# A change to a kernel

A Trainium2 kernel in Tile. Each change is traced through the code before it is run; then its result is given, and at the end why.

## The inputs

From the reference program:

~~~python
D_MODEL = 1024
BATCH = 1
SEQ = 1024
DEPTH = 1
EPS = 1e-6
HG_HEADS = 8
HG_DK = 128
HG_DV = D_MODEL // HG_HEADS
HG_KW = HG_HEADS * HG_DK
HG_VW = HG_HEADS * HG_DV
HG_CHUNK = 32
CONV_WIDTH = D_MODEL
CONV_K = 31
IN_SIZES = (HG_KW, HG_KW, HG_VW, HG_VW, CONV_WIDTH, CONV_WIDTH, D_MODEL, D_MODEL)
IN_SPLITS = tuple(int(s) for s in np.cumsum(IN_SIZES)[:-1])
N_IN = sum(IN_SIZES)
PEER_HEADS = 8
PEER_NKEYS = 128
PEER_EXPERTS = PEER_NKEYS * PEER_NKEYS
PEER_DQ = 256
PEER_TOPK = 16
PEER_BLOCK = 128
kernel_name = 'hybrid_hgrn2_conformer_peer_adaln'
_drawn_inputs = setup_inputs
def setup_inputs(seed: int = 0) -> dict:
    key = jax.random.key(seed)
    ks = jax.random.split(key, 24)
    L = DEPTH
    def nrm(k, shape, scale):
        return jax.random.normal(k, shape, jnp.float32) * scale
    return {
        'x': nrm(ks[0], (BATCH, SEQ, D_MODEL), 1.0),
        'c': nrm(ks[1], (BATCH, D_MODEL), 1.0),
        'ada_w': nrm(ks[2], (L, D_MODEL, 6 * D_MODEL), 0.5 * D_MODEL ** -0.5),
        'ada_b': nrm(ks[3], (L, 6 * D_MODEL), 0.02),
        'norm1_g': 1.0 + nrm(ks[4], (L, D_MODEL), 0.02),
        'w_in': nrm(ks[5], (L, D_MODEL, N_IN), D_MODEL ** -0.5),
        'lb_logits': nrm(ks[6], (L + 1, HG_KW), 0.5),
        'hg_norm_g': 1.0 + nrm(ks[7], (L, HG_VW), 0.02),
        'w_a': nrm(ks[8], (L, HG_VW, D_MODEL), HG_VW ** -0.5),
        'conv_w': nrm(ks[9], (L, CONV_K, CONV_WIDTH), CONV_K ** -0.5),
        'conv_b': nrm(ks[10], (L, CONV_WIDTH), 0.02),
        'conv_ln_g': 1.0 + nrm(ks[11], (L, CONV_WIDTH), 0.02),
        'conv_ln_b': nrm(ks[12], (L, CONV_WIDTH), 0.02),
        'w_b': nrm(ks[13], (L, CONV_WIDTH, D_MODEL), CONV_WIDTH ** -0.5),
        'w_out': nrm(ks[14], (L, D_MODEL, D_MODEL), D_MODEL ** -0.5),
        'norm2_g': 1.0 + nrm(ks[15], (L, D_MODEL), 0.02),
        'peer_wq': nrm(ks[16], (L, D_MODEL, PEER_HEADS * PEER_DQ), D_MODEL ** -0.5),
        'peer_keys': nrm(ks[17], (L, PEER_HEADS, 2, PEER_NKEYS, PEER_DQ // 2), (PEER_DQ // 2) ** -0.5),
        'peer_u': nrm(ks[18], (L, PEER_EXPERTS, D_MODEL), D_MODEL ** -0.5),
        'peer_v': nrm(ks[19], (L, PEER_EXPERTS, D_MODEL), PEER_HEADS ** -0.5),
        'final_g': 1.0 + nrm(ks[20], (D_MODEL,), 0.02),
    }
def setup_inputs(seed=0):
    import zlib
    import numpy as np
    out = dict(_drawn_inputs(seed))
    spreads = {}
    factors = {'ada_b': 3.433,
     'norm1_g': 8.0,
     'hg_norm_g': 22.152,
     'conv_b': 64.0,
     'conv_ln_g': 64.0,
     'conv_ln_b': 64.0,
     'norm2_g': 52.561,
     'final_g': 8.098}
    for name, (base, spread) in spreads.items():
        noise = np.random.default_rng([zlib.crc32(name.encode()), seed]).standard_normal(out[name].shape)
        drawn = base * np.exp(spread * noise) if base else spread * noise
        out[name] = jnp.asarray(drawn.astype(out[name].dtype))
    for name, factor in factors.items():
        out[name] = (out[name] * factor).astype(out[name].dtype)
    return out
~~~

## The kernel

This version passes the check below. Parts that the changes do not touch are left out, as marked.

~~~python
from collections import deque
from contextlib import ExitStack
import numpy as np
import concourse.bass as bass
from concourse import mybir
F32 = mybir.dt.float32
F32R = mybir.dt.float32r
BF16 = mybir.dt.bfloat16
I32 = mybir.dt.int32
U32 = mybir.dt.uint32
AF = mybir.ActivationFunctionType
OP = mybir.AluOpType
AX = mybir.AxisListType
PSUM = bass.MemoryType.PSUM
P = 128
S = 1024
D = 1024
KB = D // P
EPS = 1e-6
TAPS = 31
HALO = TAPS - 1
HEADS = 8
TOPK = 16
NKEYS = 128
T = 512
NB = T // P
CHUNKS = S // T
PASSES = [([0, 1, 2], 3), ([4, 5, 6], 2)]
WIDE = 3
DENSE = [b for bs, nu in PASSES for b in bs[:nu]]
MIXED = [b for bs, nu in PASSES for b in bs[nu:]]
GATHERED = [3, 7]
IGRP = 8
TG = 16
LAG = 2
AHEAD = 2
RATE_PICK = 0.6
RATE_GATHER = 0.2
HASTE = 1.05
LATER = 300
SOONER = 300
REC_BUFS = 2
NORM_RATE = 0.5
NORM_AT = 1
REC_RATE = 2.5
GL_BUFS = 4
BEATS = 2
GAT_BUFS = 3
GAT_MORE = 3
VRAW = 3
TAP_RATE = 0.9
ADA_RATE = 0.15
ROWS = [TOPK // (a + 1) for a in range(TOPK)]
NCAND = sum(ROWS)
LEVELS = [64, 32, 16, 8, 4, 2]
NEG = -3.0e38
LBMIN = 2.0 ** -63
SEL = 4
def bcast_row(ap, n):
    return bass.AP(tensor=ap.tensor, offset=ap.offset, ap=[[0, P], [1, n]])
class Side:
    def __init__(self):
        self.jobs = []
    def start(self, gen, rate):
        self.jobs.append([gen, rate, 0.0, 0])
        return self.jobs[-1]
    def tick(self, tc=None, later=0):
        if tc:
            tc.cur_priority += later
        for job in list(self.jobs):
            job[2] += job[1]
            while job[2] >= 1:
                job[2] -= 1
                job[3] += 1
                if next(job[0], self) is self:
                    self.jobs.remove(job)
                    break
        if tc:
            tc.cur_priority -= later
    def drain(self, n=None):
        while self.jobs and n != 0:
            for _ in self.jobs.pop(0)[0]:
                pass
            n = n and n - 1
    def until(self, ready):
        while not ready():
            for job in list(self.jobs):
                next(job[0], None)
def layer_kernel(tc, a, out):
    def tile_pool(name, bufs, **kw):
        return tc.tile_pool(name=name, bufs=bufs, reuse_waits="tile", **kw)
    nc = tc.nc
    side, rec, norm = Side(), Side(), Side()
    taps, due = deque(), [0.0]
    def work_taps(n):
        while n and taps:
            f, *args = taps.popleft()
            f(*args)
            n -= 1
    beats, seen = deque(maxlen=BEATS), [0]
    def tick():
        code = nc.cur_bb.bb.instructions
        n = len(code)
        for i in range(n - 1, seen[0] - 1, -1):
            if code[i].engine == mybir.EngineType.DVE:
                beats.append(code[i].name)
                break
        side.tick(tc, LATER)
        if len(beats) == BEATS:
            for ins in code[n:]:
                if ins.engine == mybir.EngineType.DVE:
                    tc.add_manual_dep(ins, beats[0], mybir.DependencyInfo(
                        mybir.DependencyClass.NoSync, mybir.DependencyReason.DATA), reason="pace")
        rec.tick(tc, -SOONER)
        norm.tick(tc, -SOONER)
        due[0] = min(due[0] + TAP_RATE, 2.0)
        work_taps(int(due[0]))
        due[0] -= int(due[0])
        seen[0] = len(code)
    ctx = ExitStack()
    with ctx:
        def pool(name, bufs, space=None, right=False):
            kw = {"space": space} if space else {}
            if right:
                kw["side"] = "right"
            return ctx.enter_context(tile_pool(name=name, bufs=bufs, **kw))
        const = pool("const", 1)
        dram = pool("dram", 1, bass.MemoryType.DRAM)
        small = pool("small", 2)
        ctx_gps = ctx.enter_context(ExitStack())
        spare = [ctx_gps.enter_context(tile_pool(name="gps", bufs=1, space=PSUM, side="right"))]
        turn = [0, 0]
        def bank():
            turn[0] += 1
            return spare[turn[0] % len(spare)].tile([P, 4, P], F32, name="gps")
        def cload(name, shape, dt=F32, where=const):
            t = where.tile(shape, dt, name=name)
            nc.sync.dma_start(t, a[name])
            return t
# ... lines 140 to 145 left out
        lmask = const.tile([P, len(LEVELS) + 1, 64], mybir.dt.int8, name="lmask8")
        with tile_pool(name="mask", bufs=1) as mp:
            nc.vector.tensor_copy(lmask, cload("lmask", [P, len(LEVELS) + 1, 64], I32, mp))
        meanw = const.tile([P, P], F32, name="meanw")
        nc.vector.memset(meanw, 1.0 / D)
        state = const.tile([P, HEADS, P], F32, name="state")
        nc.vector.memset(state, 0.0)
        def rstd_of(ssq, n, scale, tag):
            m = small.tile([P, n], F32, name=tag + "m")
            nc.vector.tensor_scalar(m, ssq, scale, EPS, op0=OP.mult, op1=OP.add)
            t = small.tile([P, n], F32, name=tag + "t")
            r = small.tile([P, n], F32, name=tag + "r")
# ... lines 158 to 166 left out
        lb = const.tile([P, KB], F32, name="lb")
        lbc = const.tile([P, KB], F32, name="lbc")
        lmx = small.tile([P, KB], F32, name="lmx")
        le = small.tile([P, 2, KB], F32, name="le")
# ... lines 171 to 179 left out
        rows = dram.tile([8, D], F32, name="rows")
        SH1, A1, G1, SH2, A2, G2 = range(6)
        def ada(js, cols=None):
            with tile_pool(name="ada", bufs=2, side="right") as ap_:
                cT = cload("cT", [P, KB], where=ap_)
                cs = ap_.tile([P, KB], F32, name="cs", bufs=1)
                nc.scalar.activation(cs, cT, AF.Sigmoid)
                nc.vector.tensor_mul(cs, cs, cT)
                csb = ap_.tile([P, KB, P], F32, name="csb", bufs=1)
                nc.vector.tensor_copy(csb, cs[:, :, None].to_broadcast([P, KB, P]))
                for j in js:
                    v, hf = divmod(j, 2)
                    hs = slice(512 * hf, 512 * hf + 512)
                    b = ap_.tile([P, 512], F32, name="adab")
                    nc.sync.dma_start(b, bcast_row(a["ada_b"][512 * j:512 * j + 512], 512))
                    if v in (A1, A2):
                        g = ap_.tile([P, 512], F32, name="adag")
                        nc.sync.dma_start(g, bcast_row(a["norm1_g" if v == A1 else "norm2_g"][hs], 512))
                    ps = bank().rearrange("p x i -> p (x i)")
                    for kh in range(2):
                        w = ap_.tile([P, 4, 512], F32, name="adaw", bufs=3 if cols else 2)
                        nc.sync.dma_start(w, a["ada_w"][j][:, 4 * kh:4 * kh + 4])
                        for k in range(4):
                            nc.tensor.matmul(ps, csb[:, 4 * kh + k], w[:, k], start=kh + k == 0, stop=kh + k == 4)
                        yield
                    r = ap_.tile([P, 512], F32, name="adar")
                    nc.vector.tensor_add(r, ps, b)
                    if v in (A1, A2):
                        nc.vector.scalar_tensor_tensor(r, r, 1.0, g, op0=OP.add, op1=OP.mult)
                    if cols:
                        ps = bank()
                        for x in range(4):
                            nc.tensor.transpose(ps[:, x], r[:, P * x:P * x + P], ident)
                        nc.vector.tensor_copy(cols[v][:, 4 * hf:4 * hf + 4], ps[:, :, 0])
                    else:
                        nc.sync.dma_start(rows[v:v + 1, hs], r[0:1])
        def row(where, i, name, bufs=1):
            t = where.tile([P, D], F32, name=name, bufs=bufs)
            nc.sync.dma_start(t, bcast_row(rows[i], D))
            return t
        def split(hi, lo, src):
            nc.scalar.activation(hi, src, AF.Copy)
            nc.vector.tensor_sub(lo, src, hi.bitcast(F32))
        def transpose_split(pp, src, hi, lo, b):
            for k0 in range(0, KB, 4):
                ps = pp.tile([P, 4, P], F32, name="hps")
                for k in range(4):
                    nc.tensor.transpose(ps[:, k], src[:, P * (k0 + k):P * (k0 + k + 1)], ident)
                d = (slice(None), slice(k0, k0 + 4), slice(P * b, P * b + P))
                split(hi[d], lo[d], ps)
        h1d = dram.tile([S, D], F32, name="h1d")
        u2d = dram.tile([S, D], F32, name="u2d")
        mbd = dram.tile([P, KB, S], F32, name="mbd")
        sgd = dram.tile([P, KB, S], F32, name="sgd")
        cvd = dram.tile([P, KB, S], F32, name="cvd")
        ogd = dram.tile([P, KB, S], F32, name="ogd")
        u2s = dram.tile([len(PASSES), 2, P, KB, P * WIDE], F32, name="u2s")
        wd = dram.tile([S // TG, P, NKEYS, TG], F32, name="wd")
        GQ, GF, GI, GG, GCA, GCB, GGA, GGB = range(8)
        class Mm:
            def __init__(self, mc, plan):
                self.wp = mc.enter_context(tile_pool(name="wp", bufs=4))
                self.acc = mc.enter_context(tile_pool(name="acc", bufs=3, space=PSUM))
                self.hps = mc.enter_context(tile_pool(name="hps", bufs=3, space=PSUM))
                spare.append(mc.enter_context(tile_pool(name="gpx", bufs=1, space=PSUM)))
                mc.callback(spare.pop)
                self.plan = deque(plan)
                self.ready = deque()
                self.ahead = False
            def prepare(self):
                if self.plan:
# ... lines 251 to 253 left out
                    for k in range(2):
                        raw = self.wp.tile([P, 4, 256], F32, name="raw", bufs=2)
                        nc.sync.dma_start(raw, a[name][i][:, 4 * k:4 * k + 4])
                        hi = self.wp.tile([P, 4, 256], F32R, name="whi")
                        lo = self.wp.tile([P, 4, 256], F32R, name="wlo")
                        split(hi, lo, raw)
                        r.append((hi, lo))
                    self.ready.append((name, i, r))
                    tc.cur_priority += SOONER
            def weights(self, name, i):
                if not self.ready:
                    self.prepare()
                n, j, r = self.ready.popleft()
                assert (n, j) == (name, i)
                self.ahead = not self.ready
                return r
            def mm3(self, ps, l, r, step):
                for k in range(KB):
                    nc.tensor.matmul(ps, l(0, k), r(0, k), start=k == 0, stop=False)
                    nc.tensor.matmul(ps, l(0, k), r(1, k), start=False, stop=False)
                    nc.tensor.matmul(ps, l(1, k), r(0, k), start=False, stop=k == KB - 1)
                    if k % step == step - 1:
                        tick()
                if self.ahead:
                    self.ahead = False
                    self.prepare()
            def feat(self, w, m, act):
                s = slice(P * m, P * m + P)
                ps = self.acc.tile([P, T], F32, name="acc")
                self.mm3(ps, lambda i, k: w[k // 4][i][:, k % 4, s],
                         lambda i, k: act[i][k] if isinstance(act[i], list) else act[i][:, k], 2)
                return ps
            def tok(self, ws, bs, act):
                ps = self.acc.tile([P, 2, 256], F32, name="acc")
                for x, (w, b) in enumerate(zip(ws, bs)):
                    s = slice(P * b, P * b + P)
                    self.mm3(ps[:, x], lambda i, k: act[i][:, k, s], lambda i, k: w[k // 4][i][:, k % 4], 4)
                return ps
        def normed(M, where, raw):
            for b in range(S // P):
                xt = where.tile([P, D], F32, name="xt", bufs=2)
                nc.sync.dma_start(xt, a["x"][P * b:P * b + P])
                xn = where.tile([P, D], F32, name="xn", bufs=2)
                ssq = small.tile([P, 1], F32, name="ssq")
# ... lines 298 to 300 left out
                for k0 in range(0, KB, 4):
                    ps = M.hps.tile([P, 4, P], F32, name="hps")
# ... lines 303 to 305 left out
        def modulate(raw, u, cols):
            for c in range(CHUNKS):
                for k in range(KB):
                    t = raw[:, k, T * c:T * c + T]
                    nc.vector.tensor_scalar(t, t, cols[A1][:, k:k + 1], cols[SH1][:, k:k + 1],
                                            op0=OP.mult, op1=OP.add)
                    split(u[c][0][:, k], u[c][1][:, k], t)
        def gate(M, where, u, sec, g, dst):
            wg = M.weights("w_in", 4 * sec + g)
            sg = where.tile([P, 2, S], F32, name="sgo")
            for m in range(2):
                for c in range(CHUNKS):
                    nc.scalar.activation(sg[:, m, T * c:T * c + T], M.feat(wg, m, u[c]), AF.Sigmoid)
            nc.sync.dma_start(dst[:, 2 * g:2 * g + 2], sg)
        def conv_in(M, cp, u, g):
            wb = M.weights("w_in", 4 * GCB + g)
            sg = cp.tile([P, 2, S], F32, name="sg")
            for m in range(2):
                for c in range(CHUNKS):
                    nc.scalar.activation(sg[:, m, T * c:T * c + T], M.feat(wb, m, u[c]), AF.Sigmoid)
            wa = M.weights("w_in", 4 * GCA + g)
            for m in range(2):
                while len(taps) > TAPS * (GL_BUFS - 1):
                    work_taps(1)
                gl = cp.tile([P, HALO + S], F32, name="gl", bufs=GL_BUFS)
                nc.gpsimd.memset(gl[:, :HALO], 0.0)
                for c in range(CHUNKS):
                    ts = slice(T * c, T * c + T)
                    nc.vector.tensor_mul(gl[:, HALO + T * c:HALO + T * c + T], M.feat(wa, m, u[c]), sg[:, m, ts])
                ys = []
                for j in range(TAPS):
                    taps.append((tap, cp, gl, ys, 2 * g + m, j))
        def tap(cp, gl, ys, cb, j):
            if j == 0:
                ys.append(cp.tile([P, S], F32, name="y", bufs=2))
                nc.vector.tensor_scalar(ys[0], gl[:, :S], convw[:, cb, 0:1], vecs[:, 0, cb:cb + 1],
                                        op0=OP.mult, op1=OP.add)
            else:
                nc.vector.scalar_tensor_tensor(ys[0], gl[:, j:j + S], convw[:, cb, j:j + 1], ys[0],
                                               op0=OP.mult, op1=OP.add)
            if j == TAPS - 1:
                nc.sync.dma_start(cvd[:, cb], ys[0])
        def conv_norm(M, cp, c, ch):
            cv = []
            for k in range(KB):
                cv.append(cp.tile([P, T], F32, name="cv", bufs=KB + 1))
                nc.sync.dma_start(cv[k], cvd[:, k, T * c:T * c + T])
            ch += [], []
            yield
            ps = M.hps.tile([P, T], F32, name="hps")
            for k in range(KB):
                nc.tensor.matmul(ps, meanw, cv[k], start=k == 0, stop=k == KB - 1)
            mean = cp.tile([P, T], F32, name="mean")
            nc.scalar.activation(mean, ps, AF.Copy)
            yield
            ps = M.hps.tile([P, T], F32, name="hps")
            for k in range(KB):
                nc.vector.tensor_sub(cv[k], cv[k], mean)
                sq = cp.tile([P, T], F32, name="sq", bufs=2)
                nc.scalar.activation(sq, cv[k], AF.Square)
                nc.tensor.matmul(ps, meanw, sq, start=k == 0, stop=k == KB - 1)
                yield
            vv = cp.tile([P, T], F32, name="sq", bufs=2)
            nc.vector.tensor_scalar(vv, ps, EPS, None, op0=OP.add)
            rs = mean
            nc.scalar.activation(rs, vv, AF.Ln)
            nc.scalar.activation(rs, rs, AF.Exp, scale=-0.5)
            yield
            nc.vector.tensor_mul(vv, vv, rs)
            nc.vector.tensor_mul(vv, vv, rs)
            nc.vector.tensor_scalar(vv, vv, -0.5, 1.5, op0=OP.mult, op1=OP.add)
            nc.vector.tensor_mul(rs, rs, vv)
            for k in range(KB):
                y = cv[k]
                nc.vector.scalar_tensor_tensor(y, y, vecs[:, 1, k:k + 1], rs, op0=OP.mult, op1=OP.mult)
                sq = cp.tile([P, T], F32, name="sq", bufs=2)
                nc.scalar.activation(sq, y, AF.Sigmoid, bias=vecs[:, 2, k:k + 1])
                nc.vector.scalar_tensor_tensor(y, y, vecs[:, 2, k:k + 1], sq, op0=OP.add, op1=OP.mult)
                ch[0].append(cp.tile([P, T], F32R, name=f"chi{k}"))
                ch[1].append(cp.tile([P, T], F32R, name="cv", bufs=KB + 1))
                split(ch[0][k], ch[1][k], y)
                yield
        def conv_out(M, cp, c, ch):
            for g in range(4):
                wy = M.weights("w_b", g)
                for m in range(2):
                    d = mbd[:, 2 * g + m, T * c:T * c + T]
                    sg = cp.tile([P, T], F32, name="sgb")
                    nc.sync.dma_start(sg, d)
                    nc.vector.tensor_mul(sg, M.feat(wy, m, ch), sg)
                    nc.sync.dma_start(d, sg)
        def merge(M, where, c, mg):
            ts = slice(T * c, T * c + T)
            with tile_pool(name="mgt", bufs=2) as mt:
                og = ([mt.tile([P, T], F32R, name=f"oghi{k}", bufs=1) for k in range(KB)], [])
                raw = [mt.tile([P, T], F32, name="oglo", bufs=KB + 1) for _ in range(KB)]
                for k in range(KB):
                    nc.sync.dma_start(raw[k], ogd[:, k, ts])
                for k in range(KB):
                    og[1].append(mt.tile([P, T], F32R, name="oglo", bufs=KB + 1))
                    split(og[0][k], og[1][k], raw[k])
                for g in range(4):
                    wy = M.weights("w_a", g)
                    for m in range(2):
                        k = 2 * g + m
                        sg = mt.tile([P, T], F32, name="sg2")
                        nc.sync.dma_start(sg, sgd[:, k, ts])
                        mb = mt.tile([P, T], F32, name="mb")
# ... lines 414 to 417 left out
        def out_norm(M, c, mg, u2):
            with tile_pool(name="on", bufs=2) as mt:
                grow, arow, shrow = (row(mt, v, f"row{v}") for v in (G1, A2, SH2))
                h = mt.tile([P, NB, D], F32, name="h", bufs=1)
                ssq = [small.tile([P, 2], F32, name=f"ssq{b}") for b in range(NB)]
                last = None
                def turn(b, un):
                    transpose_split(M.hps, un, u2[0], u2[1], b)
                    gb = NB * c + b
                    for n, (blocks, nu) in enumerate(PASSES):
                        if gb in blocks[:nu]:
                            o = P * blocks.index(gb)
                            for x in range(2):
                                nc.sync.dma_start(u2s[n, x, :, :, o:o + P],
                                                  u2[x][:, :, P * b:P * b + P].bitcast(F32))
                for p in range(2):
                    ws = [M.weights("w_out", 2 * p), M.weights("w_out", 2 * p + 1)]
                    cs = slice(512 * p, 512 * p + 512)
                    for b in range(NB):
                        r = slice(T * c + P * b, T * c + P * b + P)
                        xt = mt.tile([P, 512], F32, name="xr")
# ... lines 439 to 456 left out
        def project(M, hp, g, u):
            q = hp.tile([P, 2, T], F32, name="q", bufs=2)
            w = M.weights("w_in", 4 * GQ + g)
            for m in range(2):
                nc.scalar.activation(q[:, m], M.feat(w, m, u), AF.Copy)
            f = hp.tile([P, 2, T], F32, name="f", bufs=2)
            w = M.weights("w_in", 4 * GF + g)
            for m in range(2):
                nc.scalar.activation(f[:, m], M.feat(w, m, u), AF.Sigmoid)
                h = 2 * g + m
                nc.vector.tensor_scalar(f[:, m], f[:, m], lbc[:, h:h + 1], lb[:, h:h + 1], op0=OP.mult, op1=OP.add)
            v = hp.tile([P, NB, 256], F32, name="v", bufs=2)
            w = M.weights("w_in", 4 * GI + g)
            for b in range(0, NB, 2):
                nc.scalar.activation(v[:, b:b + 2], M.tok((w, w), (b, b + 1), u), AF.Copy)
            zg = hp.tile([P, NB, 256], F32, name="zg", bufs=2)
            w = M.weights("w_in", 4 * GG + g)
            for b in range(0, NB, 2):
                ps = M.tok((w, w), (b, b + 1), u)
                nc.scalar.activation(zg[:, b:b + 2], ps, AF.Sigmoid)
                nc.vector.tensor_mul(zg[:, b:b + 2], ps, zg[:, b:b + 2])
            return q, f, v, zg
        def recurs(M, hp, c, u, between):
            scanm = hp.tile([P, P], F32, name="scanm")
            nc.vector.memset(scanm, 1.0)
            for g in range(4):
                z = project(M, hp, g, u)
                rec.drain()
                rec.start(recur(M, hp, g, c, z, scanm), REC_RATE)
                between(g)
        def recur(M, hp, g, c, z, scanm):
            q, f, v, zg = z
            shape = [P, 2, T]
            bc = hp.tile(shape, F32, name="bc")
            e = hp.tile(shape, F32, name="e", bufs=REC_BUFS)
            k = hp.tile(shape, F32, name="k")
# ... lines 493 to 499 left out
            sc = hp.tile([P, 2, NB, P], F32, name="sc")
            def ch(t, m, b):
                return t[:, m, P * b:P * b + P]
            for m in range(2):
                ps = M.hps.tile([P, NB, P], F32, name="hps")
                for b in range(NB):
                    nc.tensor.matmul(ps[:, b], ch(k, m, b), ch(q, m, b), start=True, stop=True)
                yield
                nc.vector.tensor_mul(sc[:, m], ps, ident[:, None, :].to_broadcast([P, NB, P]))
            for li, h in reversed(list(enumerate(LEVELS + [1]))):
                e = hp.tile(shape, F32, name="e", bufs=REC_BUFS)
                qk = hp.tile(shape, F32, name="qk", bufs=REC_BUFS)
# ... lines 512 to 529 left out
                ps = M.hps.tile([P, 2, NB, 64], F32, name="hps")
# ... lines 531 to 542 left out
            e = hp.tile(shape, F32, name="e", bufs=REC_BUFS)
            qk = hp.tile(shape, F32, name="qk", bufs=REC_BUFS)
# ... lines 545 to 548 left out
            el = small.tile([P, 2, NB], F32, name="el")
# ... lines 550 to 556 left out
            for m in range(2):
                ps = M.hps.tile([P, NB, P], F32, name="hps")
                for b in range(NB):
                    nc.tensor.transpose(ps[:, b], ch(e, m, b), ident)
                nc.scalar.activation(kt[:, m], ps, AF.Copy)
            o = q.rearrange("p m t -> p (m t)").rearrange("p (b c) -> p b c", c=256)
            for m in range(2):
                h = 2 * g + m
                ps = M.hps.tile([P, NB, P], F32, name="hps")
                for b in range(NB):
                    vb = v[:, b, P * m:P * m + P]
                    nc.tensor.matmul(ps[:, b], sc[:, m, b], vb, start=True, stop=False)
                    nc.tensor.matmul(ps[:, b], ch(qk, m, b), state[:, h], start=False, stop=True)
                    pu = M.hps.tile([P, P], F32, name="hps")
                    nc.tensor.matmul(pu, kt[:, m, b], vb, start=True, stop=True)
# ... lines 572 to 576 left out
            hrow = hp.tile([P, 256], F32, name="hrow")
# ... lines 578 to 580 left out
            ssq = small.tile([P, 2 * NB], F32, name="hssq")
# ... lines 582 to 587 left out
            for _ in range(6):
                yield
            yield from recur_end(M, hp, g, o, c)
        def recur_end(M, hp, g, o, c):
            for m in range(2):
                ps = M.hps.tile([P, NB, P], F32, name="hps")
                for b in range(NB):
                    nc.tensor.transpose(ps[:, b], o[:, b, P * m:P * m + P], ident)
                yield
                og = hp.tile([P, T], F32, name="og")
                nc.scalar.activation(og, ps.rearrange("p b t -> p (b t)"), AF.Copy)
                nc.sync.dma_start(ogd[:, 2 * g + m, T * c:T * c + T], og)
        def topk(vals, idx, src, work):
            nc.vector.max(vals[:, 0:8], src)
            nc.vector.max_index(idx[:, 0:8], vals[:, 0:8], src)
            nc.vector.match_replace(work, vals[:, 0:8], src, NEG)
            nc.vector.max(vals[:, 8:16], work)
            nc.vector.max_index(idx[:, 8:16], vals[:, 8:16], work)
        def ask(M, c, u2):
            with tile_pool(name="ask", bufs=2, side="right") as rt:
                keys = rt.tile([P, 2 * HEADS, NKEYS], F32, name="keys", bufs=1)
                nc.sync.dma_start(keys, a["keysT"])
                sv = [peer.tile([P, 2 * HEADS, TOPK], F32, name=f"sv{b}") for b in range(NB)]
                si = [peer.tile([P, 2 * HEADS, TOPK], mybir.dt.uint16, name=f"si{b}") for b in range(NB)]
                for h in range(HEADS):
                    w = M.weights("wq", h)
                    for m in range(2):
                        l = 2 * h + m
                        qt = rt.tile([P, T], F32, name="qt")
                        nc.scalar.activation(qt, M.feat(w, m, u2), AF.Copy)
                        ps = M.hps.tile([P, NB, P], F32, name="hps")
                        for b in range(NB):
                            nc.tensor.matmul(ps[:, b], qt[:, P * b:P * b + P], keys[:, l], start=True, stop=True)
                        st = rt.tile([P, NB, P], F32, name="st")
                        nc.scalar.activation(st, ps, AF.Copy)
                        for b in range(NB):
                            wk = rt.tile([P, P], F32, name="wk")
                            topk(sv[b][:, l], si[b][:, l], st[:, b], wk)
                return {NB * c + b: (sv[b], si[b]) for b in range(NB)}
        def own(b):
            return b if b in GATHERED else b % NB
        def select(sp, b, sv, si):
            n = HEADS * TOPK
            tab = sp.tile([P, 2, TOPK, SEL * TOPK], BF16, name="tab")
            for x in range(2):
                nc.scalar.activation(tab[:, x], tri[:, x, :, None].to_broadcast([P, TOPK, SEL * TOPK]), AF.Copy)
            fi = sp.tile([P, 2 * HEADS, TOPK], BF16, name="fi")
            nc.vector.tensor_copy(fi, si)
            s4 = sv.rearrange("p (h x) k -> p h x k", x=2)
            cand = sp.tile([P, HEADS, NCAND], F32, name="cand")
# ... lines 638 to 647 left out
            ts = sp.tile([P, HEADS, TOPK], F32, name="ts")
            pos = sp.tile([P, HEADS, TOPK], U32, name="pos")
            for h in range(HEADS):
                wk = sp.tile([P, NCAND], F32, name="wk2", bufs=2)
                topk(ts[:, h], pos[:, h], cand[:, h], wk)
                yield
            tx = sp.tile([P, HEADS, TOPK], F32, name="tx")
            nc.vector.tensor_sub(tx, ts, ts[:, :, 0:1].to_broadcast([P, HEADS, TOPK]))
            nc.scalar.activation(ts, tx, AF.Exp)
            pf = sp.tile([P, n], BF16, name="pf")
            nc.vector.tensor_copy(pf, pos.rearrange("p h k -> p (h k)"))
            yield
            ij = peer.tile([P, 2, n], F32, name=f"ij{own(b)}")
            m = SEL * TOPK
            f4 = fi.rearrange("p (h x) k -> p x k h", x=2)
            def rows(v):
                return v[:, None, :].to_broadcast([P, TOPK, m])
            def lookup(dst, one, x, hs):
                ix = sp.tile([P, TOPK, SEL, TOPK], BF16, name="ix")
                nc.scalar.activation(ix, f4[:, x, :, hs, None].to_broadcast([P, TOPK, SEL, TOPK]), AF.Copy)
                ix = ix.rearrange("p a h k -> p a (h k)")
                nc.vector.tensor_mul(ix, one, ix)
                total(dst, ix)
            def total(dst, v):
                for w in (8, 4, 2):
                    nc.vector.tensor_add(v[:, :w], v[:, :w], v[:, w:2 * w])
                nc.vector.tensor_add(dst, v[:, 0], v[:, 1])
            for x in range(HEADS // SEL):
                hs = slice(SEL * x, SEL * x + SEL)
                cs = slice(m * x, m * x + m)
                ge = sp.tile([P, TOPK + 1, m], BF16, name="ge")
                nc.vector.memset(ge[:, TOPK], 0.0)
                nc.vector.tensor_tensor(ge[:, :TOPK], rows(pf[:, cs]), tab[:, 0], op=OP.is_ge)
                one = sp.tile([P, TOPK, m], BF16, name="one")
# ... lines 682 to 684 left out
                col = sp.tile([P, m], BF16, name="col")
# ... lines 686 to 693 left out
            sm = small.tile([P, HEADS], F32, name="sm")
            nc.vector.tensor_reduce(sm, ts, axis=AX.X, op=OP.add)
            nc.vector.reciprocal(sm, sm)
            gate = peer.tile([P, HEADS, TOPK], F32, name=f"gate{own(b)}")
# ... lines 698 to 700 left out
        def numbers(ij):
            n = HEADS * TOPK
            ei = gats[0].tile([P, n], I32, name="ei", bufs=2)
            ef = gats[0].tile([P, n], F32, name="ef", bufs=1)
            nc.vector.scalar_tensor_tensor(ef, ij[:, 0], float(NKEYS), ij[:, 1], op0=OP.mult, op1=OP.add)
            nc.vector.tensor_copy(ei, ef)
            return ei
        def line():
            turn[1] += 1
            return gats[turn[1] % len(gats)].tile([P, D], F32, name="gt")
        def gathered(table, ei, j):
            gt = line()
            nc.gpsimd.indirect_dma_start(out=gt, out_offset=None, in_=a[table],
                                         in_offset=bass.IndirectOffsetOnAxis(ap=ei[:, j:j + 1], axis=0))
            return gt
        def gather_u(b):
# ... lines 717 to 721 left out
            ut = gats[0].tile([P, D], F32, name="ut", bufs=1)
            nc.sync.dma_start(ut, u2d[P * b:P * b + P])
            act = gats[0].tile([P, n], F32, name="act", bufs=1)
# ... lines 725 to 732 left out
        def gather_v(b):
            y = gats[0].tile([P, D], F32, name="yg", bufs=1)
# ... lines 735 to 746 left out
        def spread(sp, b, ij, w):
# ... lines 748 to 750 left out
            tr = sp.tile([P, 3, P], F32, name="tr")
# ... lines 752 to 754 left out
            for n in range(P // 4 + 2):
                if out_:
                    ps, c = out_
                    if c % TG == 0:
                        wt = sp.tile([P, NKEYS, TG], F32, name="wt")
# ... lines 760 to 769 left out
                if n < P // 4:
                    oj = sp.tile([P, 4, P], F32, name="oj", bufs=2)
                    oi = sp.tile([P, 4, P], F32, name="oi", bufs=2)
# ... lines 773 to 782 left out
        done, weighed, picked, number, fin, gats = set(), set(), {}, {}, {}, []
        def pick(res):
            sp = ctx.enter_context(tile_pool(name="spr", bufs=1, side="right"))
            for c in range(CHUNKS):
                blocks = range(NB * c, NB * c + NB)
                for b in sorted(blocks, key=lambda b: (b not in MIXED, b not in GATHERED or c, b)):
                    while b not in res:
                        yield
                    with tile_pool(name="sel", bufs=1, side="right") as sl:
                        picked[b] = yield from select(sl, b, *res[b])
                gats.append(ctx.enter_context(tile_pool(
                    name=f"gat{c}", bufs=GAT_MORE if c else GAT_BUFS, side="right")))
                for b in sorted(blocks, key=lambda b: (b in MIXED, b)):
                    if b not in GATHERED:
                        while b in MIXED and b not in weighed:
                            yield
                        yield from spread(sp, b, *picked[b])
        def gather():
            first, later = GATHERED[0], GATHERED[1:]
            yield from gather_u(first)
            v = gather_v(first)
            for _ in v:
# ... lines 805 to 807 left out
            for b in MIXED:
                yield from gather_u(b)
            yield from v
            for b in later:
                yield from gather_u(b)
                yield from gather_v(b)
        def dense(fc):
            n = P * WIDE
            lag = AHEAD + LAG
            end = len(PASSES) * NKEYS
            yps = fc.enter_context(tile_pool(name="yps", bufs=1, space=PSUM))
            ups = fc.enter_context(tile_pool(name="ups", bufs=1, space=PSUM))
            dp = fc.enter_context(tile_pool(name="dp", bufs=2))
            up = fc.enter_context(tile_pool(name="up", bufs=2))
            fin["grow"] = row(dp, G2, "g2row")
            fin["fg"] = dp.tile([P, D], F32, name="fg", bufs=1)
            nc.sync.dma_start(fin["fg"], bcast_row(a["final_g"], D))
            raw_u, raw_v, cut_u, cut_v, acts, wg, ws, u2, ys = ({} for _ in range(9))
            def cut(pool, raw, name, shape, bufs=2):
                hi = pool.tile(shape, F32R, name=name + "hi", bufs=bufs)
                lo = pool.tile(shape, F32R, name=name + "lo", bufs=bufs)
                split(hi, lo, raw)
                return hi, lo
            def cut_half(s, kh):
                if s < end:
                    cut_u[s, kh] = cut(up, raw_u[s][:, 4 * kh:4 * kh + 4], "u", [P, 4, P], 4)
            def tokens(p):
                m = P * PASSES[p][1]
                for kh in range(2):
                    u2[kh] = up.tile([P, 2, 4, n], F32R, name=f"u2{kh}", bufs=1)
                    for x in range(2):
                        nc.sync.dma_start(u2[kh][:, x, :, :m].bitcast(F32), u2s[p, x, :, 4 * kh:4 * kh + 4, :m])
            def dots(s):
                m = P * PASSES[s // NKEYS][1]
                ps = ups.tile([P, n], F32, name="ups")
# ... lines 843 to 853 left out
                acts[s] = dp.tile([P, n // TG, TG], F32, name="act", bufs=AHEAD + 2)
                nc.scalar.activation(acts[s][:, :m // TG], ps[:, :m].rearrange("p (b t) -> p b t", t=TG), AF.Gelu)
            def weigh(s):
                m = P * PASSES[s // NKEYS][1] // TG
                w = wg[s // IGRP][:, :, s % IGRP]
                nc.vector.tensor_mul(w[:, :m], w[:, :m], acts.pop(s)[:, :m])
                hi = dp.tile([P, n], F32R, name="whi", bufs=LAG + 1)
                lo = dp.tile([P, n], F32R, name="wlo", bufs=LAG + 1)
                split(hi.rearrange("p (b t) -> p b t", t=TG), lo.rearrange("p (b t) -> p b t", t=TG), w)
                ws[s] = hi, lo
            def add(s):
                p, i = divmod(s, NKEYS)
                whi, wlo = ws.pop(s)
                vhi, vlo = cut_v.pop(s)
                first, last = i == 0, i == NKEYS - 1
                for x, b in enumerate(PASSES[p][0]):
                    r = slice(P * x, P * x + P)
                    if first:
                        ys[x] = [yps.tile([P, 512], F32, name=f"y{x}{dh}") for dh in range(2)]
                    for dh in range(2):
                        c = slice(512 * dh, 512 * dh + 512)
                        nc.tensor.matmul(ys[x][dh], whi[:, r], vhi[:, c], start=first, stop=False)
                        nc.tensor.matmul(ys[x][dh], whi[:, r], vlo[:, c], start=False, stop=False)
                    for dh in range(2):
                        c = slice(512 * dh, 512 * dh + 512)
                        nc.tensor.matmul(ys[x][dh], wlo[:, r], vhi[:, c], start=False, stop=last)
                    if last:
                        y = line()
                        for dh in range(2):
                            c = slice(512 * dh, 512 * dh + 512)
                            nc.vector.tensor_mul(y[:, c], ys[x][dh], fin["grow"][:, c])
                        side.start(finish(b, y), 0.5)
                    else:
                        tick()
            for s in range(-IGRP, end + lag):
                if s == -IGRP:
                    tokens(0)
                j = s - AHEAD + IGRP - 2
                if 0 <= j < end and j % IGRP == 0:
                    blocks = PASSES[j // NKEYS][0]
                    i = j % NKEYS
                    if i == 0:
                        side.until(lambda: done.issuperset(blocks))
                    t0 = P * blocks[0] // TG
                    wg[j // IGRP] = dp.tile([P, n // TG, IGRP, TG], F32, name="wgrp")
# ... lines 899 to 901 left out
                if 0 <= j < end:
                    raw_u[j] = up.tile([P, KB, P], F32, name="uraw", bufs=2)
                    nc.sync.dma_start(raw_u[j], a["peer_uT"][j % NKEYS])
                j = s - lag + 3
                if 0 <= j < end:
                    i = j % NKEYS
                    raw_v[j] = dp.tile([P, D], F32, name="vraw", bufs=VRAW)
# ... lines 909 to 913 left out
                if 0 <= j < end:
                    cut_v[j] = cut(dp, raw_v.pop(j), "v", [P, D])
                if 0 <= s < end:
                    if s and s % NKEYS == 0:
                        tokens(s // NKEYS)
                    dots(s)
# ... lines 920 to 923 left out
        def finish(b, y):
            ht = line()
            nc.sync.dma_start(ht, h1d[P * b:P * b + P])
            yield
            nc.vector.tensor_add(y, y, ht)
            yield
            ssq = small.tile([P, 1], F32, name="fssq")
            nc.scalar.activation(ht, y, AF.Square, accum_out=ssq)
            yield
            r = rstd_of(ssq, 1, 1.0 / D, "rs")
            nc.vector.scalar_tensor_tensor(y, y, r, fin["fg"], op0=OP.mult, op1=OP.mult)
            nc.sync.dma_start(out[P * b:P * b + P], y)
        res = {}
        plan = [("w_in", 4 * sec + g) for g in range(4) for sec in (GCB, GCA, GGB, GGA)]
        plan += [("w_in", 4 * sec + g) for g in range(4) for sec in (GQ, GF, GI, GG)]
        def whole(name, n=4):
            return [(name, g) for g in range(n)]
# ... lines 941 to 943 left out
        with ExitStack() as mc:
            M = Mm(mc, plan)
            u1p, u0c = mc.enter_context(ExitStack()), ExitStack()
            pools = (u0c.enter_context(tile_pool(name="u0p", bufs=1, side="right")),
                     u1p.enter_context(tile_pool(name="u1p", bufs=1)))
            def tiles(where, names):
                return [where.tile([P, KB, T], F32R, name=n) for n in names]
            u = [tiles(p, ("uhi", "ulo")) for p in pools]
            with tile_pool(name="un", bufs=1) as un:
                raw = un.tile([P, KB, S], F32, name="rawx")
                normed(M, un, raw)
                cols = {v: un.tile([P, KB], F32, name=f"col{v}") for v in (SH1, A1)}
                for _ in ada((2, 3, 0, 1), cols):
                    pass
                side.start(ada((4, 5, 6, 7, 8, 9, 10, 11)), ADA_RATE)
                modulate(raw, u, cols)
            with tile_pool(name="cv", bufs=1) as cp:
                for g in range(4):
                    conv_in(M, cp, u, g)
                    gate(M, cp, u, GGB, g, mbd)
                    gate(M, cp, u, GGA, g, sgd)
                work_taps(len(taps))
            side.drain()
            def rest(c):
                with tile_pool(name="u2p", bufs=1) as up:
                    u2 = tiles(up, ("u2hi", "u2lo"))
                    with tile_pool(name="mgp", bufs=1) as gp:
                        mg = tiles(gp, ("mhi", "mlo"))
                        merge(M, gp, c, mg)
                        out_norm(M, c, mg, u2)
                    if c:
                        side.until(lambda: len(picked) == NB)
                    res.update(ask(M, c, u2))
            u1d = dram.tile([2, P, KB, T], F32, name="u1d")
            for x in range(2):
                nc.sync.dma_start(u1d[x], u[1][x].bitcast(F32))
            u1p.close()
            with tile_pool(name="hg", bufs=1) as hp:
                ch = []
                cp = u0c.enter_context(tile_pool(name="cn", bufs=1, side="right"))
                recurs(M, hp, 0, u[0], lambda g: g == NORM_AT and norm.start(
                    conv_norm(M, cp, 0, ch), NORM_RATE))
                norm.drain()
                conv_out(M, cp, 0, ch)
                u0c.close()
                rec.drain()
            peer = pool("peer", 1, right=True)
            rest(0)
            picks = side.start(pick(res), RATE_PICK)
            gathers = side.start(gather(), RATE_GATHER)
            with tile_pool(name="hg", bufs=1) as hp:
                with tile_pool(name="u1q", bufs=1) as up:
                    u1 = tiles(up, ("u1hi", "u1lo"))
                    for x in range(2):
                        nc.sync.dma_start(u1[x].bitcast(F32), u1d[x])
                    recurs(M, hp, 1, u1, lambda g: None)
                with tile_pool(name="cn", bufs=1) as cp:
                    ch = []
                    for _ in conv_norm(M, cp, 1, ch):
                        tick()
                    conv_out(M, cp, 1, ch)
                    rec.drain()
            rest(1)
        with ExitStack() as fc:
            steps, blocks = HEADS * TOPK, [b for bs, nu in PASSES for b in bs]
            total = S // P * (1 + HEADS + 1 + 3 * HEADS // SEL + 1) + len(blocks) * (P // 4 + 2)
            picks[1] = (total - picks[3]) / (7 * (NKEYS - 6)) * HASTE
            total = steps * (len(MIXED) + 2 * len(GATHERED))
            gathers[1] = (total - gathers[3]) / (7 * (len(PASSES) * NKEYS - 8)) * HASTE
            dense(fc)
            side.drain()
def prepare(i):
    f = np.float32
# ... lines 1017 to 1041 left out
    d["tri"] = np.tile(np.stack([starts, np.arange(TOPK)]).astype(f), (P, 1, 1))
    d["iota"] = np.tile(np.arange(P, dtype=f), (P, 1))
    return {k: np.ascontiguousarray(v) for k, v in d.items()}
def kernel(**inputs):
# ... lines 1046 to 1051 left out
    for name, v in arrays.items():
        args[name] = nc.dram_tensor(f"in_{name}_dram", v.shape, mybir.dt.from_np(v.dtype), kind="ExternalInput").ap()
    out = nc.dram_tensor("out_0_dram", (S, D), F32, kind="ExternalOutput").ap()
# ... lines 1055 to 1059 left out
~~~

## The check

Each version is built for the chip and then run in the instruction-level simulator with its race detector on. The run must end, and the outputs must be finite and agree with the reference within bounds. A version can fail by a data race, a semaphore race, a deadlock, NaN or inf, wrong values, a read of memory that it has not written, or a refusal by the build. The simulator fills memory that was never written with NaN and refuses most reads of bytes that still belong to an earlier tile. Tile gives a tile its slot at its first write; tiles of one tag take their slots in the order in which the code first writes them, while other ready work may be reordered; a deadlock over slots is found when the kernel is built. The race detector takes semaphore waits and drains, with what follows from them, as order. Queue order serves between TensorE's matmuls and transposes, except in the row-tile case below; on another engine it does not order a compute instruction's write after an earlier compute instruction's read, whatever the distance. It also counts as data races, when nothing orders them, two engines on one PSUM bank and 32-partition quadrant, reads included; two matmuls from different row tiles of one tiling mode into one bank and quadrant; and two Pool instructions in which different Q7 cores both read or both write the same 16 partitions, the cores being counted from each operand's start partition. A wait on an engine's compute instruction covers its earlier compute instructions. Most reads of SBUF or PSUM bytes last written under another tensor's name are refused, padding included.

## Change 1, to the kernel above

~~~diff
--- before.py
+++ after.py
@@ -42,11 +42,13 @@
 REC_BUFS = 2
 NORM_RATE = 0.5
 NORM_AT = 1
+END_WAIT = 20
+ACC = 2
 REC_RATE = 2.5
 GL_BUFS = 4
 BEATS = 2
-GAT_BUFS = 3
-GAT_MORE = 3
+GAT_BUFS = 2
+GAT_MORE = 4
 VRAW = 3
 TAP_RATE = 0.9
 ADA_RATE = 0.15
@@ -90,7 +92,7 @@
     def tile_pool(name, bufs, **kw):
         return tc.tile_pool(name=name, bufs=bufs, reuse_waits="tile", **kw)
     nc = tc.nc
-    side, rec, norm = Side(), Side(), Side()
+    side, rec, norm, tail = Side(), Side(), Side(), Side()
     taps, due = deque(), [0.0]
     def work_taps(n):
         while n and taps:
@@ -113,6 +115,7 @@
                         mybir.DependencyClass.NoSync, mybir.DependencyReason.DATA), reason="pace")
         rec.tick(tc, -SOONER)
         norm.tick(tc, -SOONER)
+        tail.tick()
         due[0] = min(due[0] + TAP_RATE, 2.0)
         work_taps(int(due[0]))
         due[0] -= int(due[0])
@@ -239,8 +242,8 @@
         class Mm:
             def __init__(self, mc, plan):
                 self.wp = mc.enter_context(tile_pool(name="wp", bufs=4))
-                self.acc = mc.enter_context(tile_pool(name="acc", bufs=3, space=PSUM))
-                self.hps = mc.enter_context(tile_pool(name="hps", bufs=3, space=PSUM))
+                self.acc = mc.enter_context(tile_pool(name="acc", bufs=ACC, space=PSUM))
+                self.hps = mc.enter_context(tile_pool(name="hps", bufs=6 - ACC, space=PSUM))
                 spare.append(mc.enter_context(tile_pool(name="gpx", bufs=1, space=PSUM)))
                 mc.callback(spare.pop)
                 self.plan = deque(plan)
@@ -481,6 +484,7 @@
             nc.vector.memset(scanm, 1.0)
             for g in range(4):
                 z = project(M, hp, g, u)
+                tail.drain()
                 rec.drain()
                 rec.start(recur(M, hp, g, c, z, scanm), REC_RATE)
                 between(g)
@@ -559,7 +563,7 @@
                 for b in range(NB):
                     nc.tensor.transpose(ps[:, b], ch(e, m, b), ident)
                 nc.scalar.activation(kt[:, m], ps, AF.Copy)
-            o = q.rearrange("p m t -> p (m t)").rearrange("p (b c) -> p b c", c=256)
+            o = hp.tile([P, NB, 256], F32, name="o")
             for m in range(2):
                 h = 2 * g + m
                 ps = M.hps.tile([P, NB, P], F32, name="hps")
@@ -585,10 +589,10 @@
             o4 = o.rearrange("p b (m c) -> p (b m) c", c=P)
             nc.vector.tensor_mul(o4, o4, r[:, :, None].to_broadcast([P, 2 * NB, P]))
             nc.vector.tensor_mul(o, o, zg)
-            for _ in range(6):
-                yield
-            yield from recur_end(M, hp, g, o, c)
+            tail.start(recur_end(M, hp, g, o, c), 1)
         def recur_end(M, hp, g, o, c):
+            for _ in range(END_WAIT):
+                yield
             for m in range(2):
                 ps = M.hps.tile([P, NB, P], F32, name="hps")
                 for b in range(NB):
@@ -957,12 +961,12 @@
                     pass
                 side.start(ada((4, 5, 6, 7, 8, 9, 10, 11)), ADA_RATE)
                 modulate(raw, u, cols)
-            with tile_pool(name="cv", bufs=1) as cp:
-                for g in range(4):
-                    conv_in(M, cp, u, g)
-                    gate(M, cp, u, GGB, g, mbd)
-                    gate(M, cp, u, GGA, g, sgd)
-                work_taps(len(taps))
+            cvc = ExitStack()
+            cp = cvc.enter_context(tile_pool(name="cv", bufs=1, side="right"))
+            for g in range(4):
+                conv_in(M, cp, u, g)
+                gate(M, cp, u, GGB, g, mbd)
+                gate(M, cp, u, GGA, g, sgd)
             side.drain()
             def rest(c):
                 with tile_pool(name="u2p", bufs=1) as up:
@@ -980,13 +984,19 @@
             u1p.close()
             with tile_pool(name="hg", bufs=1) as hp:
                 ch = []
-                cp = u0c.enter_context(tile_pool(name="cn", bufs=1, side="right"))
-                recurs(M, hp, 0, u[0], lambda g: g == NORM_AT and norm.start(
-                    conv_norm(M, cp, 0, ch), NORM_RATE))
+                def between(g):
+                    if g == NORM_AT:
+                        work_taps(len(taps))
+                        cvc.close()
+                        ch.append(u0c.enter_context(tile_pool(name="cn", bufs=1, side="right")))
+                        ch.append([])
+                        norm.start(conv_norm(M, *ch[:1], 0, ch[1]), NORM_RATE)
+                recurs(M, hp, 0, u[0], between)
                 norm.drain()
-                conv_out(M, cp, 0, ch)
+                conv_out(M, ch[0], 0, ch[1])
                 u0c.close()
                 rec.drain()
+                tail.drain()
             peer = pool("peer", 1, right=True)
             rest(0)
             picks = side.start(pick(res), RATE_PICK)
@@ -1003,6 +1013,7 @@
                         tick()
                     conv_out(M, cp, 1, ch)
                     rec.drain()
+                    tail.drain()
             rest(1)
         with ExitStack() as fc:
             steps, blocks = HEADS * TOPK, [b for bs, nu in PASSES for b in bs]
~~~

### Trace

1. The diff, in order.
   - Constants: `END_WAIT = 20` and `ACC = 2` are new. `GAT_BUFS` goes 3 to 2 and `GAT_MORE` 3 to 4 (tag `gt`, pools `gat0` and `gat1`).
   - A fourth `Side`, `tail`, is ticked after `norm`.
   - `acc` goes 3 to 2 banks and `hps` 3 to 4.
   - `tail.drain()` now precedes `rec.drain()` in `recurs`.
   - `o` becomes its own `hp` tile, `[P, 4, 256]` F32, and no longer a view of `q`.
   - `recur_end` is started on `tail`, and its wait moves inside it.
   - Pool `cv` moves to the right side and stays open until `between(1)`. The left-over taps move into `recurs`, and `cn` opens there.
   - Two `tail.drain()` calls are added at the chunk ends.

2. PSUM. `gps`, `gpx`, `acc` and `hps` take 1 + 1 + 2 + 4 = 8 banks, as 1 + 1 + 3 + 3 did. The skill's PSUM page gives 8 banks of 2 KiB, and each of these tiles is at most 2048 B. Does any code need three `acc` tiles at once? `feat` and `tok` each take one and the printed callers consume it at once, so two suffice. The use in `out_norm` and `merge` is partly left out.

3. SBUF for `cv` beside `hg`. `cv` holds `sg` 8192, `gl` 4 x 4224 = 16896 (1054 x 4 rounded up to 32 B), `y` 8192 and `sgo` 8192, so 41472 B. `cn` holds `cv` 9 x 2048 = 18432, `mean` 2048, `sq` 4096, eight `chi` 16384 and `sgb` 2048, so 43008 B. `cv` with `hg` is therefore smaller than `cn` with `hg`, which the old version already fitted. `hg` grows by `o`, 4096 B. In chunk 1, where `u1q` and the gather pool stand beside `hg`, `gat0` loses one 4096 B line, so the sum is level. In chunk 0 no peer or gather pool is open yet. The full total cannot be formed because `recur` and `spread` are partly left out.

4. Stack order on the right. `u0p` is entered, the first `ada` closes, then `cv` is entered. `side.start(ada(...))` only creates a generator, and its pool opens at the first `next`, in a tick after `cv` opened. `side.drain()` closes it before `cvc.close()`. At `between(1)` `cv` is on top; it closes, and `cn` is entered into `u0c`. Nothing on the right is opened out of order. On the left, `u1p.close()` has no `cv` above it and `hg` follows. This closes.

5. Taps. Do they use a closed pool, or does `conv_norm` read `cvd` too early? `work_taps` in `tick` runs during `project(0)` and `project(1)` with `cv` open. `between(1)` calls `work_taps(len(taps))`, and only then `cvc.close()` and `norm.start`. Every `nc.sync.dma_start(cvd[:, cb], ys[0])` is traced before the `cvd` loads, so Tile orders them.

6. `ch`. `ch.append(pool)` then `ch.append([])`: `ch[0]` is the pool and `ch[1]` is the list. `norm.start(conv_norm(M, *ch[:1], 0, ch[1]), ...)` passes M, pool, 0, list, matching `(M, cp, c, ch)`. `conv_out(M, ch[0], 0, ch[1])` matches after `norm.drain()`.

7. `o` with one buffer. One project has 32 ticks: 8 for `q`, 8 for `f`, 8 for `v`, 8 for `zg`. At 2.5 per tick that allows 80 steps of `recur`. On its end `tail.start` runs; `tail` waits 20 ticks or is drained before the next `rec.start`. If `rec` ends only in `rec.drain()`, the tail of g overlaps `recur` of g+1, and the new `o` waits for the old to be released. Can that lock `hps`? The pending `ps` of m = 0 and m = 1 hold two of four slots, and `pu` tiles feed the state. A slot remains for the tail's transposes, one at a time. The state lines are left out, but the printed structure shows no cycle. A write of `o` after an older read on another engine is a tracked release.

8. Chunk ends. `rec.drain()` then `tail.drain()` both stand inside `hg`, so `o` and `og` are used while their pool is open. `ogd` is complete in trace order before `merge`. The tail's transposes and ScalarE copies have legal operands. This closes.

9. `line()` in the finishing phase. `turn[1] % 2` alternates `gat0` (A, now 2 slots) and `gat1` (B, now 4). At the last add of pass 0, three `y` lines are taken with no tick between them, then each `finish` takes `ht`. Suppose `y0` is on B: B holds y0, y2 and A holds y1. Without a gather between, `ht0` is A, `ht1` B, `ht2` A. `ht2` waits for `y1`, which finishes through `ht1`. It closes.

10. Suppose `y0` is on A and no gather comes between: A gets y0, y2, then `ht1`; B gets y1, `ht0`, `ht2`. `ht1` waits for `y0`, and `finish` of y0 needs only `ht0` on B. It closes.

11. Suppose `y0` is on A and one gather line falls between `y2` and `ht0`. The order is y0 A, y1 B, y2 A, gt B, `ht0` A. A has two slots, held by y0 and y2. y0 is released only after `nc.vector.tensor_add(y, y, ht)` with `ht0`. y2 needs `ht2`, also A and later in the tag's order. That is a cycle. With three slots, `ht0` had a place. With `y0` on B in the same case, B takes y0, y2, `ht0` and `ht2` in four slots, which fits.

12. Is the case of step 11 met? `finish` has rate 0.5, so `ht0` comes on the second tick. `gathers` stands earlier in `side.jobs`; its rate is (640 - done) / 1736 x 1.05, at most 0.387. Over two ticks it fires with a share of at most about 0.77. `gathers` should still be active then: pass 1's `until` needs block 6 spread, so `gather_u(6)` is done, and the rest of `v` and block 7 remain. The parity depends on lines and waiting yields in `gather_u` and `gather_v`, which are left out, as are the ticks in `dots`. The case is possible and not established by the printed lines.

13. The end of pass 1. The last add has no `tick`, and `side.drain()` takes jobs one after another. `HASTE` makes the gathers end before the last steps, so the lines are y0, y1, y2, `ht0`, `ht1`, `ht2`, the cases of steps 9 and 10. Before `gat1` opens, two `gt` slots serve only gathers, each released by its consumer. Fewer buffers there cost time.

14. Weighing. The pool moves, `tail`, `o` and the bank split close on printed lines. The riskiest new access is the first write of `ht` in `finish` against a two-slot `gat0`; it closes in three of the four cases of steps 9 to 11, by `ht0` finding a slot on B or on a free A slot. The remaining case would be a slot deadlock at build, on a parity that cannot be read here. The forecast is that the version passes, with deadlock as the main alternative.

Verdict before the run: it passes the check (chance of passing: 60 in 100).

### Result

The version deadlocked.

~~~text
DeadlockException: Deadlock detected!
Tile gt_27843 (needed by I-27844, InstDMACopy from kernel.py::930) is waiting for a slot of tag 'gt' (without tag= or offset=, a tile's tag is its name) of pool 'gat0' (bufs=2); all of that tag's slots are held by gt_27790, gt_27808.
Tile gt_28127 (needed by I-28130, InstDMACopy from kernel.py::717) is waiting for a slot of tag 'gt' (without tag= or offset=, a tile's tag is its name) of pool 'gat1' (bufs=4); all of that tag's slots are held by gt_27799, gt_27845, gt_28006, gt_28076.
If the tiles on a line above must be live at the same time, raise bufs= for their tag or give some of them another tag.
  line 1066, in kernel: with _tile.TileContext(nc, schedule_with_timeline_sim=True) as tc:
~~~

## Trying a fix

Step 11 found it. gt_27843, written by the h1d load in finish, is ht0; gat0's two holders, gt_27790 and gt_27808, are y0 and y2. GAT_BUFS = 2 set it off. gat1's line is a later indirect gather, likely backed up behind it. Each pool needs one slot beyond its y lines.

~~~diff
--- before.py
+++ after.py
@@ -712,5 +712,5 @@
         def line():
             turn[1] += 1
-            return gats[turn[1] % len(gats)].tile([P, D], F32, name="gt")
+            return gats[min(turn[1] % 3, len(gats) - 1)].tile([P, D], F32, name="gt")
         def gathered(table, ei, j):
             gt = line()
~~~

Three consecutive y lines now put one on gat0 and two on gat1, whatever the phase. That leaves one and two slots, so each ht can follow as earlier gathers release theirs; even y and ht together fit 2 and 4. Pool sizes stay unchanged, and with only gat0 open the index is 0. Remaining risks are left-out users that hold several lines, and a race fault in the moved pools that the deadlock hid. Passing is likely. Chance of passing: 82 in 100.

The patched version passed the check.

The run confirms that the patched version builds and passes, though it was not run on a chip. The patch cures the fault: once both pools are open, the three y lines and the three `ht` lines of a pass each split one and two over `gat0` and `gat1`, so they fit in 2 and 4 slots. That no other user holds a line until a later one comes rests on left-out lines of the gathers; the passing run bears it out for this build. The sentence "Each pool needs one slot beyond its y lines" is too strict: in step 10 `gat0` is full with y0 and y2, and the case still closes because `ht0` is on `gat1`. It gives up the even alternation, so two of three lines now fall on `gat1`. The backlog of the later gather behind this cycle, marked likely, is not confirmed by the run.

## Why change 1 failed

The rule is the stated one: tiles of one tag are first written in code order, so a tile that waits for a slot blocks every later one of its tag. If the release of every held slot needs the waiting tile or such a later one, no slot comes free. Here y0 needs `ht0`, the waiting tile, and y2 needs `ht2`, a later one in `gat0`. Before the change `GAT_BUFS = 3` and `GAT_MORE = 3` left `ht0` a place beside y0 and y2, whatever the parity.

On a chip. The build stops while the instructions are being ordered, so no program exists and nothing reaches a chip.

The trace in hindsight. Step 11 found the cycle exactly. Step 12 rightly left the case as possible. The error is in step 14, which set it against three cases that close and forecast a pass. The message shows that the case was met: y2 and `ht0` are both on `gat0`, so under the alternation a line on `gat1` was taken between them.

Step 12 already held better evidence in the printed rates: by its own share of at most about 0.77, a gather line could well fall between y2 and `ht0` while gathers ran. A cut that is safe only for some parities, with nothing printed to exclude the others, deserved a forecast of deadlock. 

Step 9 is also loose: `ht2` there can take the slot of `ht0` as well as that of `y1`. Steps 9 and 10 missed the `fssq` order across blocks, which ties block 1 to block 0.

To carry over. When a change cuts the slots of a tag shared by a paced side job and a consumer that holds several tiles at once, count the held tiles for each interleaving and parity, and let one unclosed case decide the forecast unless the code rules that case out.
